# A change to a kernel

A Trainium2 kernel in Tile for eight cores. Each change is traced through the code before it is run; then its result is given, and at the end why.

## The inputs

From the reference program:

~~~python
D_MODEL = 1024
BATCH = 1
SEQ = 512
DEPTH = 1
CHUNK = 64
Q_BLOCK = 128
FOX_HEADS = D_MODEL // 128
FOX_HD = 64
FOX_W = FOX_HEADS * FOX_HD
ML_HEADS = 4
ML_HD = D_MODEL // 8
ML_W = ML_HEADS * ML_HD
CONV_K = 4
N_MEM = 256
X_HEADS = 4
X_HD = D_MODEL // X_HEADS
D_FF = 4 * D_MODEL
N_BRANCH = 2
EPS = 1e-6
SPLIT_SIZES = (FOX_W, FOX_W, FOX_W, FOX_HEADS,
               2 * ML_W, ML_W, ML_W, ML_HEADS, ML_HEADS,
               N_BRANCH * D_MODEL)
IN_WIDTH = sum(SPLIT_SIZES)
SPLIT_POINTS = tuple(int(s) for s in np.cumsum(SPLIT_SIZES)[:-1])
kernel_name = "hybrid_fox_mlstm_gated_trunk"
_drawn_inputs = setup_float32
def setup_float32(seed: int = 0) -> dict:
    key = jax.random.key(0)
    ks = jax.random.split(key, 32)
    f32 = jnp.float32
    def nrm(k, shape, fan_in):
        return jax.random.normal(k, shape, f32) * (fan_in ** -0.5)
    def gain(k, shape):
        return 1.0 + 0.02 * jax.random.normal(k, shape, f32)
    return {
        "x": jax.random.normal(ks[0], (BATCH, SEQ, D_MODEL), f32),
        "mem": jax.random.normal(ks[1], (BATCH, N_MEM, D_MODEL), f32),
        "norm_mix": gain(ks[2], (DEPTH, D_MODEL)),
        "norm_xattn": gain(ks[3], (DEPTH, D_MODEL)),
        "norm_mem": gain(ks[4], (DEPTH, D_MODEL)),
        "norm_mlp": gain(ks[5], (DEPTH, D_MODEL)),
        "w_in": nrm(ks[6], (DEPTH, D_MODEL, IN_WIDTH), D_MODEL),
        "b_fox_f": jax.random.uniform(ks[7], (DEPTH, FOX_HEADS), f32, 2.0, 5.0),
        "b_mlstm_i": 0.1 * jax.random.normal(ks[8], (DEPTH, ML_HEADS), f32),
        "b_mlstm_f": jax.random.uniform(ks[9], (DEPTH, ML_HEADS), f32, 3.0, 6.0),
        "b_gate": 0.01 * jax.random.normal(ks[10], (DEPTH, N_BRANCH * D_MODEL), f32),
        "conv_w": nrm(ks[11], (DEPTH, CONV_K, 2 * ML_W), CONV_K),
        "conv_b": 0.01 * jax.random.normal(ks[12], (DEPTH, 2 * ML_W), f32),
        "mlstm_norm": gain(ks[13], (DEPTH, ML_W)),
        "w_up_fox": nrm(ks[14], (DEPTH, FOX_W, D_MODEL), FOX_W),
        "w_up_mlstm": nrm(ks[15], (DEPTH, ML_W, D_MODEL), ML_W),
        "w_mix_out": nrm(ks[16], (DEPTH, D_MODEL, D_MODEL), D_MODEL),
        "w_xq": nrm(ks[17], (DEPTH, D_MODEL, D_MODEL), D_MODEL),
        "w_xkv": nrm(ks[18], (DEPTH, D_MODEL, 2 * D_MODEL), D_MODEL),
        "w_xo": nrm(ks[19], (DEPTH, D_MODEL, D_MODEL), D_MODEL),
        "w_mlp_in": nrm(ks[20], (DEPTH, D_MODEL, D_FF), D_MODEL),
        "w_mlp_out": nrm(ks[21], (DEPTH, D_FF, D_MODEL), D_FF),
        "norm_final": gain(ks[22], (D_MODEL,)),
    }
def setup_float32(seed=0):
    import zlib
    import numpy as np
    out = dict(_drawn_inputs(seed))
    spreads = {}
    factors = {'norm_mix': 4.647,
     'norm_xattn': 8.0,
     'norm_mem': 8.0,
     'norm_mlp': 9.179,
     'b_mlstm_i': 64.0,
     'b_gate': 8.0,
     'conv_b': 24.327,
     'mlstm_norm': 8.0,
     'norm_final': 22.46}
    for name, (base, spread) in spreads.items():
        noise = np.random.default_rng([zlib.crc32(name.encode()), seed]).standard_normal(out[name].shape)
        drawn = base * np.exp(spread * noise) if base else spread * noise
        out[name] = __import__('jax').numpy.asarray(drawn.astype(out[name].dtype))
    for name, factor in factors.items():
        out[name] = (out[name] * factor).astype(out[name].dtype)
    return out
def setup_inputs():
    return {k: jnp.asarray(v).astype(jnp.bfloat16) for k, v in setup_float32(0).items()}
~~~

## The kernel

This version passes the check below. Parts that the changes do not touch are left out, as marked.

~~~python
from concourse import mybir
import concourse.bass as bass
BF = mybir.dt.bfloat16
F16 = mybir.dt.float16
F32 = mybir.dt.float32
AF = mybir.ActivationFunctionType
ALU = mybir.AluOpType
AX = mybir.AxisListType
G8 = [list(range(8))]
ALL = ("core_a", "core_b", "hbm")
def input_shard_spec():
    return {
        "b_fox_f": (None, ALL),
        "b_mlstm_i": (None, ("core_a", "core_b")),
        "b_mlstm_f": (None, ("core_a", "core_b")),
        "b_gate": (None, ALL),
        "mlstm_norm": (None, ALL),
        "w_mlp_in": (None, None, ALL),
        "w_mlp_out": (None, ALL, None),
        "w_xq": (None, "hbm", ("core_a", "core_b")),
        "w_xo": (None, ("core_a", "core_b"), "hbm"),
    }
def kernel(tc, ins, outs):
# ... lines 24 to 29 left out
    with ExitStack() as es:
        cst = es.enter_context(tc.tile_pool(name="cst", bufs=1))
        big = es.enter_context(tc.tile_pool(name="big", bufs=1))
        wk = es.enter_context(tc.tile_pool(name="wk", bufs=2))
        ps = es.enter_context(tc.tile_pool(name="ps", bufs=1, space=bass.MemoryType.PSUM))
        def pt_(shape, dt, name, tag, bufs):
            return ps.tile(list(shape), dt, name=name, tag=tag, bufs=bufs)
        def pj(shape=(128, 512), dt=F32, name="pj"):
            return pt_(shape, dt, name, "pj", 2)
        def at(shape=(128, 512), dt=F32, name="at"):
            return pt_(shape, dt, name, "at", 2)
        def tp(shape, dt, name="tp"):
            return pt_(shape, dt, name, "tp", 2)
        def sm(shape, dt=F32, name="sm"):
            return pt_(shape, dt, name, "sm", 1)
        def nm(shape=(128, 512), dt=F32, name="nm"):
            return pt_(shape, dt, name, "nm", 1)
        nc.scalar.preload_act_table_set("natural_log_exp_and_others")
        xt = [big.tile([128, 1024], BF, name=f"x{j}") for j in range(4)]
        pra = cst.tile([8, 128], BF, name="pra")
# ... lines 50 to 55 left out
        wqk = big.tile([128, 8, 128], BF, name="wqk")
        wmqk = big.tile([128, 2, 8, 128], BF, name="wmqk", tag="wmqk")
        wmq, wmk = wmqk[:, 0], wmqk[:, 1]
        NV = 3 + 64 + 128 + 64
        wv = big.tile([128, 8, NV], BF, name="wv", tag="wv")
        wg = big.tile([128, 8, 256], BF, name="wg", tag="wg")
        def win(dst, off, n):
            nc.sync.dma_start(out=dst, in_=w_in[:, :, bass.ds(off, n)])
        win(wv[:, :, 0:1], 1536 + pid, 1)
        win(wv[:, :, 1:2], 3596 + head, 1)
        win(wv[:, :, 2:3], 3592 + head, 1)
        win(wv[:, :, 3:67], 1024 + pid * 64, 64)
        win(wv[:, :, 67:131], 2568 + pid * 64, 64)
        win(wv[:, :, 131:195], 2632 + head * 256 - pid * 64, 64)
        win(wv[:, :, 195:259], 3080 + pid * 64, 64)
        mt = [big.tile([128, 1024], BF, name=f"m{j}") for j in range(2)]
        for j in range(2):
            nc.sync.dma_start(out=mt[j][:], in_=mem[j * 128:(j + 1) * 128, :])
        win(wmq, 1544 + head * 128, 128)
        win(wmk, 2056 + head * 128, 128)
        win(wqk[:, :, 0:64], pid * 64, 64)
        win(wqk[:, :, 64:128], 512 + pid * 64, 64)
        def const(shape, dt, val, name, eng=None):
            t = cst.tile(shape, dt, name=name)
            (eng or nc.gpsimd).memset(t[:], val)
            return t
        def ident(dt, name):
            t = const([128, 128], dt, 0.0, name)
            nc.gpsimd.affine_select(out=t[:], in_=t[:], compare_op=ALU.not_equal, fill=1.0, base=0, pattern=[[-1, 128]], channel_multiplier=1)
            return t
        id16 = ident(F16, "id16")
        idb = ident(BF, "idb")
        prc = cst.tile([8, 128], BF, name="prc")
        prb = cst.tile([48, 128], BF, name="prb")
        gpid = nc.gpsimd.partition_id()
        ghead = gpid // 2
        nc.gpsimd.dma_start(out=prc[0:4, :], in_=ins["conv_w"][0][:, bass.ds(ghead * 128, 128)])
        nc.gpsimd.dma_start(out=prc[4:8, :], in_=ins["conv_w"][0][:, bass.ds(512 + ghead * 128, 128)])
        zrow = const([1, 512], BF, 0.0, "zrow", nc.vector)
        def zero_bank(t):
            nc.tensor.matmul(t[:], lhsT=zrow[:, 0:128], rhs=zrow[:], start=True, stop=False, skip_group_check=True)
        eps = const([128, 1], F32, 1e-6, "eps", nc.vector)
        eps256 = const([128, 1], F32, 256e-6, "eps256", nc.vector)
        leps = const([128, 1], F32, -13.815510557964274, "leps", nc.vector)
        ones_f = const([128, 1], F32, 1.0, "ones_f", nc.vector)
        onesh = const([128, 128], F16, 1.0, "onesh", nc.vector)
        onesb = const([128, 128], BF, 1.0, "onesb", nc.vector)
        onesr = const([1, 512], BF, 1.0, "onesr", nc.vector)
        nhalf = const([128, 4], F32, -0.5, "nhalf", nc.vector)
        gb = cst.tile([128, 3], BF, name="gb")
# ... lines 106 to 110 left out
        cb = cst.tile([1, 256], BF, name="cb")
# ... lines 112 to 115 left out
        pmask = const([128, 128], F32, 0.0, "pmask")
        nc.gpsimd.affine_select(out=pmask[:], in_=pmask[:], compare_op=ALU.is_ge, fill=1e4, base=0, pattern=[[1, 128]], channel_multiplier=-1)
        idf = ident(F32, "idf")
        zero_f = const([128, 1], F32, 0.0, "zero_f")
        gn = cst.tile([128, 64], BF, name="gn")
        gnh = cst.tile([128, 64], F32, name="gnh")
        nc.gpsimd.dma_start(out=gn[:], in_=ins["mlstm_norm"][:, :].to_broadcast([128, 64]))
        qT = big.tile([128, 512], F16, name="qT")
        kT = big.tile([128, 512], F16, name="kT")
        nc.gpsimd.memset(qT[64:128, :], 0.0)
        nc.gpsimd.memset(qT[64:65, :], 1.0)
        nc.gpsimd.memset(qT[96:97, :], 1.0)
        vml = big.tile([128, 4, 129], F16, name="vml")
        nc.gpsimd.memset(vml[:, :, 128:129], 1.0)
        for i, n in enumerate(["norm_xattn", "norm_mem", "norm_mlp"]):
            nc.gpsimd.dma_start(out=prb[i * 8:(i + 1) * 8, :], in_=ins[n][0].rearrange("(k p) -> k p", p=128))
        nc.gpsimd.dma_start(out=prb[24:32, :], in_=ins["norm_final"][:].rearrange("(k p) -> k p", p=128))
        nc.gpsimd.dma_start(out=prb[32:34, :], in_=ins["b_gate"][0].rearrange("(k p) -> k p", p=128))
        wxkv = big.tile([128, 2, 8, 256], BF, name="wxkv")
        wxk, wxv = wxkv[:, 0], wxkv[:, 1]
        wxq = big.tile([128, 4, 256], BF, name="wxq")
        wxo = big.tile([128, 2, 512], BF, name="wxo")
        xkv = ins["w_xkv"][0].rearrange("(k p) n -> p k n", p=128)
        nc.sync.dma_start(out=wxk, in_=xkv[:, :, bass.ds(head * 256, 256)])
        nc.sync.dma_start(out=wxq[:], in_=ins["w_xq"][0].rearrange("(k p) n -> p k n", p=128))
        win(wg[:], 3600 + pid * 256, 256)
        nc.sync.dma_start(out=wxv, in_=xkv[:, :, bass.ds(1024 + head * 256, 256)])
        nc.sync.dma_start(out=wxo[:], in_=ins["w_xo"][0].rearrange("(k p) n -> p k n", p=128))
        xo_n = big.tile([64, 1024], BF, name="xo_n")
        nc.sync.dma_start(out=xo_n[:], in_=x[bass.ds(pid * 64, 64), :])
        wup = big.tile([128, 8, 1024], BF, name="wup")
        nc.sync.dma_start(out=wup[0:64], in_=ins["w_up_fox"][0].rearrange("(r p) n -> p r n", p=64))
        nc.sync.dma_start(out=wup[64:128], in_=ins["w_up_mlstm"][0].rearrange("(r p) n -> p r n", p=64))
        wmix = big.tile([128, 8, 1024], BF, name="wmix")
        nc.sync.dma_start(out=wmix[:], in_=ins["w_mix_out"][0].rearrange("(k p) n -> p k n", p=128))
        w1 = big.tile([128, 8, 512], BF, name="w1")
        w2 = big.tile([128, 4, 1024], BF, name="w2")
        nc.sync.dma_start(out=w1[:], in_=ins["w_mlp_in"][0].rearrange("(k p) n -> p k n", p=128))
        nc.sync.dma_start(out=w2[:], in_=ins["w_mlp_out"][0].rearrange("(k p) n -> p k n", p=128))
        par = cst.tile([128, 16], F32, name="par")
# ... lines 156 to 162 left out
        dg = cst.tile([128, 8, 128], F16, name="dg")
        xT = big.tile([128, 8, 512], F16, name="xT")
        ssq = cst.tile([128, 4], F32, name="ssq")
        for j, t in enumerate(xt):
            if j % 2 == 0:
                jk = wk.tile([128, 1024], BF, name="jk", tag="jka", bufs=1)
                nc.scalar.activation(out=jk[:], in_=t[:], func=AF.Square, accum_out=ssq[:, j:j + 1])
            else:
                jk = wk.tile([128, 1024], BF, name="jk", tag="jkv", bufs=1)
                nc.vector.scalar_tensor_tensor(out=jk[:], in0=t[:], scalar=1.0, in1=t[:], op0=ALU.mult, op1=ALU.mult, accum_out=ssq[:, j:j + 1])
            rr = wk.tile([128, 1], F32, name="rr", tag="rrx", bufs=4)
            nc.scalar.activation(out=rr[:], in_=ssq[:, j:j + 1], func=AF.Ln, scale=1.0 / 1024, bias=eps[:])
            nc.scalar.activation(out=rr[:], in_=rr[:], func=AF.Exp, scale=-0.5)
            xr = wk.tile([128, 1024], F16, name="xr", tag="xr")
# ... lines 177 to 183 left out
        vfx = big.tile([128, 4, 64], F16, name="vfx")
        zn = big.tile([128, 2, 4], F32, name="zn")
        src = big.tile([128, 2, 4], F32, name="src")
        ig = big.tile([128, 2, 4], F32, name="ig")
        nc.vector.memset(ig[:, 0, :], 0.0)
        mo = big.tile([128, 4, 64], F32, name="mo")
        mog = big.tile([128, 4, 64], F32, name="mog")
# ... lines 191 to 199 left out
        ab = big.tile([128, 2, 4], F32, name="ab")
# ... lines 201 to 204 left out
        shl = big.tile([128, 2, 2, 4], F16, name="shl")
# ... lines 206 to 209 left out
        zrow = const([1, 512], BF, 0.0, "zrow", nc.vector)
        def zero_bank(t):
            nc.tensor.matmul(t[:], lhsT=zrow[:, 0:128], rhs=zrow[:], start=True, stop=False, skip_group_check=True)
        cols = sm([128, 3, 4], name="cols")
# ... lines 214 to 218 left out
        am = big.tile([128, 2, 4], F32, name="am")
        nc.vector.tensor_tensor(out=am[:], in0=cols[:, 0:2, :], in1=ig[:], op=ALU.add)
        ahl = big.tile([128, 2, 2, 4], F16, name="ahl")
# ... lines 222 to 227 left out
        Mb = big.tile([128, 512], F32, name="Mb", tag="x1")
        nc.vector.tensor_tensor_scan(Mb[:], a[:], zero_f[:].to_broadcast([128, 512]), 0.0, ALU.max, ALU.max)
        nc.vector.tensor_scalar(out=gnh[:], in0=gn[:], scalar1=0.5, scalar2=None, op0=ALU.mult)
        zc = cst.tile([128, 1], F32, name="zc")
        nc.vector.tensor_scalar(out=zc[:], in0=src[:, 0, 0:1], scalar1=0.0, scalar2=None, op0=ALU.mult)
        nc.scalar.activation(out=mo[:], in_=mo[:], func=AF.Tanh, scale=0.5, bias=zc[:])
        nc.vector.scalar_tensor_tensor(out=mog[:], in0=mo[:], scalar=1.0, in1=gnh[:].unsqueeze(1).to_broadcast([128, 4, 64]), op0=ALU.add, op1=ALU.mult)
        qkT = []
        us = []
        for name, w, o in (("mq", wmq, 0), ("mk", wmk, 4)):
            p = pj(name="p" + name)
            for k in range(8):
                nc.tensor.matmul(p[:], lhsT=w[:, k, :], rhs=xT[:, k, :], start=(k == 0), stop=(k == 7))
            u = big.tile([128, 515], F16, name="u" + name)
            nc.gpsimd.memset(u[:, 0:3], 0.0)
            nc.scalar.copy(out=u[:, 3:515], in_=p[:])
            us.append(u)
        pab = cst.tile([128, 48], F32, name="pab")
        prt2 = pj([128, 34], BF, "prt2")
        nc.tensor.transpose(prt2[:], prb[0:34, :], idb[0:34, 0:34])
        nc.vector.tensor_copy(out=pab[:, 0:34], in_=prt2[:])
        g_xa, g_mem, g_mlp, g_fin = (pab[:, i * 8:(i + 1) * 8] for i in range(4))
        hbg = cst.tile([128, 2], F32, name="hbg")
        nc.vector.tensor_scalar(out=hbg[:], in0=pab[:, 32:34], scalar1=0.5, scalar2=None, op0=ALU.mult)
        mT = big.tile([128, 8, 256], F16, name="mT")
        ssm = cst.tile([128, 2], F32, name="ssm")
        for j, t in enumerate(mt):
            jk = wk.tile([128, 1024], BF, name="jk", tag="jka", bufs=1)
            nc.scalar.activation(out=jk[:], in_=t[:], func=AF.Square, accum_out=ssm[:, j:j + 1])
        nc.vector.tensor_scalar(out=ssm[:], in0=ssm[:], scalar1=1.0 / 1024, scalar2=1e-6, op0=ALU.mult, op1=ALU.add)
        nc.gpsimd.tensor_tensor(out=ssm[:], in0=ssm[:], in1=nhalf[:, 0:2], op=ALU.pow)
        for j, t in enumerate(mt):
            xr = wk.tile([128, 1024], F16, name="xr", tag="xr")
            nc.vector.tensor_scalar(out=xr[:], in0=t[:], scalar1=ssm[:, j:j + 1], scalar2=None, op0=ALU.mult)
            p = pj([128, 8, 128], F16, "xtp")
            for k in range(8):
                nc.tensor.transpose(p[:, k, :], xr[:, k * 128:(k + 1) * 128], id16[:])
            for q_ in range(2):
                nc.vector.tensor_tensor(out=mT[:, q_ * 4:q_ * 4 + 4, j * 128:(j + 1) * 128], in0=p[:, q_ * 4:q_ * 4 + 4, :], in1=g_mem[:, q_ * 4:q_ * 4 + 4].unsqueeze(2).to_broadcast([128, 4, 128]), op=ALU.mult)
        p = pj(name="pqk")
        for k in range(8):
            nc.tensor.matmul(p[:], lhsT=wqk[:, k, :], rhs=xT[:, k, :], start=(k == 0), stop=(k == 7))
        nc.scalar.activation(out=qT[0:64, :], in_=p[0:64, :], func=AF.Copy, scale=0.125)
        nc.scalar.copy(out=kT[0:64, :], in_=p[64:128, :])
        c = pj(name="cbc")
        for i in range(4):
            for v in range(2):
                nc.tensor.matmul(c[64 + v * 32:96 + v * 32, i * 128:(i + 1) * 128], lhsT=ahl[:, v, 0, i:i + 1].to_broadcast([128, 32]), rhs=id16[:], start=True, stop=True, skip_group_check=True)
        nc.vector.tensor_copy(out=kT[64:128, :], in_=c[64:128, :])
        for u, o in zip(us, (0, 4)):
            name = "mq" if o == 0 else "mk"
            c = tp([128, 512], F32, "c" + name)
            nc.tensor.matmul(c[:], lhsT=cb[:, o * 32:o * 32 + 128], rhs=onesr[:], start=True, stop=False)
            for t in range(4):
                nc.tensor.matmul(c[:], lhsT=dg[:, o + t, :], rhs=u[:, t:t + 512], start=False, stop=(t == 3))
            e = wk.tile([128, 512], F32, name="esil", tag="esil")
            nc.scalar.activation(out=e[:], in_=c[:], func=AF.Tanh, scale=0.5, bias=zc[:])
            r = big.tile([128, 512], F16, name="s" + name)
            nc.vector.scalar_tensor_tensor(out=r[:], in0=e[:], scalar=1.0, in1=c[:], op0=ALU.add, op1=ALU.mult)
            qkT.append(r)
        mqT, mkT = qkT
        for i in range(4):
            nc.tensor.matmul(cols[:, 2, i:i + 1], lhsT=Mb[0:1, i * 128:(i + 1) * 128], rhs=ones_f[0:1, 0:1], start=False, stop=True, skip_group_check=True)
        fl = big.tile([128, 4], F32, name="fl")
        nc.vector.tensor_tensor(out=fl[:], in0=am[:, 1], in1=ig[:, 1], op=ALU.subtract)
        nc.vector.tensor_tensor(out=fl[:], in0=fl[:], in1=cols[:, 2], op=ALU.subtract)
        nc.vector.tensor_scalar(out=fl[:], in0=fl[:], scalar1=40.0, scalar2=None, op0=ALU.min)
        nc.scalar.activation(out=fl[:], in_=fl[:], func=AF.Exp, scale=2.0, bias=leps[:])
        od = sm([128, 512], name="od")
        den = od[:, 256:260]
        zero_bank(od)
        rsum = big.tile([128, 4], F32, name="rsum")
        for j in range(4):
# ... lines 301 to 304 left out
            mx = wk.tile([128, 1], F32, name="mx")
            nc.vector.tensor_reduce(out=mx[:], in_=s[:, 0:n], axis=AX.X, op=ALU.max, negate=True)
            pr = wk.tile([128, 512], F16, name="pr")
# ... lines 308 to 311 left out
            pts = wk.tile([128, 4, 128], F16, name="pts")
# ... lines 313 to 318 left out
        Md = big.tile([128, 4, 128], F32, name="Md")
# ... lines 320 to 322 left out
        W = []
        for i in range(4):
# ... lines 325 to 327 left out
            w = big.tile([128, n], F16, name=f"W{i}")
            sc = 0.25 * 128 ** -0.5
            if i < 3:
                Eo = wk.tile([128, 384], F32, name="Eo", tag="Eo")
# ... lines 332 to 340 left out
        yn = big.tile([128, 4, 128], F16, name="yn")
        d = big.tile([128, 4], F32, name="den")
        ssn = big.tile([128, 4], F32, name="ssn")
        for j in range(4):
            jk2 = wk.tile([128, 128], BF, name="jk2")
# ... lines 346 to 355 left out
        yT = big.tile([128, 512], F16, name="yT")
# ... lines 357 to 360 left out
        gS = big.tile([128, 2, 512], F16, name="gS")
        with tc.manual_schedule(engines={mybir.EngineType.Activation}):
# ... lines 363 to 368 left out
        kTm = big.tile([128, 2, 256], F16, name="kTm")
        vTm = big.tile([128, 2, 256], BF, name="vTm")
        wqT = big.tile([128, 2, 512], BF, name="wqT")
        def kv(wt, dst):
            p = pj((128, 2, 256), name="pkv")
            for b in range(2):
                for k in range(8):
                    nc.tensor.matmul(p[:, b, :], lhsT=wt[:, k, b * 128:(b + 1) * 128], rhs=mT[:, k, :], start=(k == 0), stop=(k == 7))
            nc.scalar.copy(out=dst[:], in_=p[:])
# ... lines 378 to 383 left out
        aS = big.tile([128, 4, 256], F16, name="aS")
        for kk in range(2):
# ... lines 386 to 392 left out
        voS = big.tile([128, 2, 512], BF, name="voS")
# ... lines 394 to 401 left out
        h0 = big.tile([128, 512], F32, name="h0", tag="x2")
        nc.vector.tensor_copy(out=h0[:], in_=pxo[:].rearrange("p k f -> p (k f)"))
        Aall = big.tile([128, 8, 1024], F16, name="Aall", tag="Aall")
        VOall = big.tile([128, 8, 1024], BF, name="VOall", tag="VOall")
        gA = big.tile([128, 8, 2, 64], F16, name="gA")
        yA = big.tile([128, 8, 64], F16, name="yA")
# ... lines 408 to 417 left out
        H = (slice(0, 256), slice(256, 512))
# ... lines 419 to 422 left out
        t1 = big.tile([128, 512], F32, name="t1", tag="x0")
        t2 = big.tile([128, 512], F32, name="t2", tag="x1")
        mg = big.tile([128, 512], F16, name="mg")
# ... lines 426 to 436 left out
        for hf in range(2):
            for m in range(8):
                for k in range(hf * 4, hf * 4 + 4):
                    nc.tensor.matmul(ph[:, m * 64:(m + 1) * 64], lhsT=wmix[:, k, m * 128:(m + 1) * 128], rhs=mg[:, k * 64:(k + 1) * 64], start=False, stop=(k == 7), skip_group_check=True)
        h1 = big.tile([128, 512], F32, name="h1", tag="m0")
        hn = big.tile([128, 8, 64], F16, name="hn")
        sq = big.tile([128, 512], BF, name="sq1", tag="sq")
        def bc3(ap, n, f):
            return ap.unsqueeze(2).to_broadcast([128, n, f])
        def v3(ap):
            return ap.rearrange("p (k f) -> p k f", f=64)
        for hf in range(2):
            s_ = H[hf]
            nc.vector.scalar_tensor_tensor(out=h1[:, s_], in0=ph[:, s_], scalar=0.5, in1=h0[:, s_], op0=ALU.mult, op1=ALU.add)
            nc.vector.tensor_tensor(out=hn[:, hf * 4:hf * 4 + 4, :], in0=v3(h1[:, s_]), in1=bc3(g_xa[:, hf * 4:hf * 4 + 4], 4, 64), op=ALU.mult)
            nc.scalar.activation(out=sq[:, s_], in_=h1[:, s_], func=AF.Square)
        pl = at(name="pl")
        Av = Aall[:].rearrange("p (h j) (k m) -> p h j k m", j=2, k=4)
        pls = sm([128, 1], name="pls")
        for a_ in range(2):
            for k in range(8):
                for hh in range(2):
                    nc.tensor.matmul(pl[hh * 64:(hh + 1) * 64, a_ * 256:(a_ + 1) * 256], lhsT=hn[:, k, :], rhs=Av[:, 2 * hh + a_, k // 4, k % 4, :], start=(k == 0), stop=(k == 7), skip_group_check=True)
            if a_ == 0:
                for k in range(8):
                    for hh in range(2):
                        nc.tensor.matmul(pls[hh * 64:(hh + 1) * 64, :], lhsT=sq[:, k * 64:(k + 1) * 64], rhs=onesb[:, 0:1], start=(k == 0), stop=(k == 7), skip_group_check=True)
        r1 = big.tile([128, 1], F32, name="r1")
        nc.scalar.activation(out=r1[:], in_=pls[:], func=AF.Ln, scale=256.0 / 1024, bias=eps256[:])
        nc.scalar.activation(out=r1[:], in_=r1[:], func=AF.Exp, scale=-0.5)
        mx = big.tile([128, 2], F32, name="mxx")
        pe = big.tile([128, 512], F16, name="pe", tag="x3")
        pb = big.tile([128, 512], BF, name="pb")
        smx = big.tile([128, 2], F32, name="smx")
        PT = big.tile([128, 4, 128], BF, name="PT")
        for a_ in range(2):
            s_ = H[a_]
            o_ = slice(a_, a_ + 1)
            nc.vector.tensor_reduce(out=mx[:, o_], in_=pl[:, s_], axis=AX.X, op=ALU.max, negate=True)
            nc.vector.tensor_tensor(out=mx[:, o_], in0=mx[:, o_], in1=r1[:], op=ALU.mult)
            nc.scalar.activation(out=pe[:, s_], in_=pl[:, s_], func=AF.Exp, scale=r1[:], bias=mx[:, o_], accum_out=smx[:, o_])
            nc.vector.reciprocal(out=smx[:, o_], in_=smx[:, o_])
            nc.vector.tensor_scalar(out=pb[:, s_], in0=pe[:, s_], scalar1=smx[:, o_], scalar2=None, op0=ALU.mult)
            ppt = tp([128, 2, 128], BF, "ppt")
            for i in range(2):
                nc.tensor.transpose(ppt[:, i, :], pb[:, (a_ * 2 + i) * 128:(a_ * 2 + i + 1) * 128], idb[:])
            nc.vector.tensor_copy(out=PT[:, a_ * 2:a_ * 2 + 2, :], in_=ppt[:])
        VOv = VOall[:].rearrange("p (h j) (b d) -> p h j b d", j=2, b=2)
        po = nm(name="po")
        zero_bank(po)
        for a_ in range(2):
            for m in range(8):
                for hh in range(2):
                    for b in range(2):
                        nc.tensor.matmul(po[:, m * 64:(m + 1) * 64], lhsT=VOv[:, 2 * hh + a_, m // 4, b, (m % 4) * 128:(m % 4 + 1) * 128], rhs=PT[:, a_ * 2 + b, hh * 64:(hh + 1) * 64], start=False, stop=(a_ + hh + b == 3), skip_group_check=True)
        h2 = big.tile([128, 512], F32, name="h2", tag="m1")
        hn2 = big.tile([128, 8, 64], BF, name="hn2")
        sq = big.tile([128, 512], BF, name="sq2", tag="sq")
        for hf in range(2):
            s_ = H[hf]
            nc.vector.tensor_tensor(out=h2[:, s_], in0=po[:, s_], in1=h1[:, s_], op=ALU.add)
            nc.vector.tensor_tensor(out=hn2[:, hf * 4:hf * 4 + 4, :], in0=v3(h2[:, s_]), in1=bc3(g_mlp[:, hf * 4:hf * 4 + 4], 4, 64), op=ALU.mult)
            nc.scalar.activation(out=sq[:, s_], in_=h2[:, s_], func=AF.Square)
        hA = [big.tile([128, 8, 256], BF, name=f"hA{c}", tag="wxkv" if c == 0 else "wmqk") for c in range(2)]
        hv = [hA[c][:].rearrange("p r (k t f) -> p t k r f", k=4, t=2) for c in range(2)]
        aT = [big.tile([128, 4, 256], BF, name=f"aT{t}", tag="mT" if t == 0 else "m0") for t in range(2)]
        oS = [big.tile([128, 8, 8, 32], BF, name=f"oS{t}", tag="xT" if t == 0 else "oS1") for t in range(2)]
        oA = [big.tile([128, 8, 256], BF, name=f"oA{t}", tag="wv" if t == 0 else "wg") for t in range(2)]
        yG = [big.tile([32, 8, 1024], BF, name=f"yG{t}", tag="wup" if t == 0 else "wmix") for t in range(2)]
        r2 = big.tile([128, 64], F32, name="r2")
        r2v = r2[:].rearrange("p (t f) -> p t f", t=2)
        h2v = h2[:].rearrange("p (k t f) -> p t k f", t=2, f=32)
        outv = out[0].rearrange("(r t p) n -> t p r n", t=2, p=32)
        def part1(t):
            p1 = [pj((128, 2, 8, 32), name="p1"), at((128, 2, 8, 32), name="p1")]
            for f in range(4):
                for kk in range(8):
                    nc.tensor.matmul(p1[f // 2][:, f % 2], lhsT=w1[:, kk, f * 128:(f + 1) * 128], rhs=hv[kk // 4][:, t, kk % 4], start=(kk == 0), stop=(kk == 7))
                if f % 2 == 1:
                    pv_ = p1[f // 2][:].rearrange("p a r f -> p a (r f)")
                    rl = wk.tile([128, 2, 256], F32, name="rl", tag="esil")
                    nc.scalar.activation(out=rl[:], in_=pv_, func=AF.Relu)
                    nc.vector.tensor_tensor(out=aT[t][:, f - 1:f + 1, :], in0=rl[:], in1=pv_, op=ALU.mult)
        def part2(t):
            for mm in range(4):
                p = tp((128, 2, 8, 32), F32, name="p2")
                for m in range(2):
                    for f in range(4):
                        nc.tensor.matmul(p[:, m].rearrange("p r f -> p (r f)"), lhsT=w2[:, f, (mm * 2 + m) * 128:(mm * 2 + m + 1) * 128], rhs=aT[t][:, f, :], start=(f == 0), stop=(f == 3))
                dst = oS[t][:, :, mm * 2:mm * 2 + 2, :].rearrange("p r m f -> p m r f")
                if mm % 2 == 0:
                    nc.scalar.copy(out=dst, in_=p[:])
                else:
                    nc.vector.tensor_copy(out=dst, in_=p[:])
        def finish(t):
            ored = nm((128, 8, 32), name="ored")
            for r in range(8):
                nc.tensor.matmul(ored[:].rearrange("p k f -> p (k f)"), lhsT=idb[:], rhs=oA[t][:, r, :], start=(r == 0), stop=(r == 7))
            h3 = big.tile([128, 8, 32], F32, name="h3", tag=f"x{t}")
            hg = big.tile([128, 8, 32], F32, name="hg", tag=f"x{2 + t}")
            sq = wk.tile([128, 8, 32], BF, name="sq3")
            nc.vector.tensor_tensor(out=h3[:], in0=ored[:], in1=r2v[:, t].unsqueeze(1).to_broadcast([128, 8, 32]), op=ALU.mult)
            nc.vector.tensor_tensor(out=h3[:], in0=h3[:], in1=h2v[:, t], op=ALU.add)
            nc.scalar.activation(out=sq[:], in_=h3[:], func=AF.Square)
            nc.vector.tensor_tensor(out=hg[:], in0=h3[:], in1=bc3(g_fin, 8, 32), op=ALU.mult)
            prr = sm([32, 1], name="prr")
            for k in range(8):
                nc.tensor.matmul(prr[:], lhsT=sq[:, k, :], rhs=onesb[:, 0:1], start=(k == 0), stop=(k == 7))
            pyo = [(pj if c == 0 else at)((32, 512), name="pyo") for c in range(2)]
            for k in range(8):
                nc.tensor.transpose(pyo[k // 4][:, (k % 4) * 128:(k % 4 + 1) * 128], hg[:, k, :], idf[:])
            r3 = wk.tile([32, 1], F32, name="r3")
            nc.scalar.activation(out=r3[:], in_=prr[:], func=AF.Ln, scale=1.0 / 1024, bias=eps[0:32, :])
            nc.scalar.activation(out=r3[:], in_=r3[:], func=AF.Exp, scale=-0.5)
            yR = big.tile([32, 1024], BF, name=f"yR{t}")
            nc.vector.tensor_scalar(out=yR[:, 0:512], in0=pyo[0][:], scalar1=r3[:], scalar2=None, op0=ALU.mult)
            nc.scalar.activation(out=yR[:, 512:1024], in_=pyo[1][:], func=AF.Copy, scale=r3[:])
            return yR
        with tc.collective(replica_groups=G8, shared_outs=[t_[:] for t_ in hA + oA + yG], sems=6) as cc:
            def send(i, dst, s_, **kw):
                inc = cc.remote_dma_broadcast_einops(dst, s_, remote_sem=cc.sems[i], **kw)
                cc.wait_inc(cc.sems[i], inc, acquire=[dst])
            def send_o(t):
                send(2 + t, oA[t][:], oS[t][:].rearrange("p s m f -> p s (m f)"), rearrange="R p S f -> S p R f")
            def send_y(t, yR):
                send(4 + t, yG[t][:], yR[:], repeat="R p f -> S p R f")
                nc.sync.dma_start(out=outv[t], in_=yG[t][:])
            for c in range(2):
                send(c, hA[c][:], hn2[:, c * 4:c * 4 + 4, :].rearrange("p k f -> p (k f)"), repeat="R p f -> S p R f")
            pq = sm([128, 64], name="pq")
            for k in range(8):
                nc.tensor.matmul(pq[:], lhsT=onesb[:], rhs=sq[:, k * 64:(k + 1) * 64], start=(k == 0), stop=(k == 7))
            nc.vector.tensor_scalar(out=r2[:], in0=pq[:], scalar1=1.0 / 1024, scalar2=1e-6, op0=ALU.mult, op1=ALU.add)
            nc.vector.reciprocal(out=r2[:], in_=r2[:])
            part1(0)
            part2(0)
            send_o(0)
            part1(1)
            y0 = finish(0)
            part2(1)
            send_o(1)
            send_y(0, y0)
            send_y(1, finish(1))
~~~

## The check

Each version is built for the chip and then run in the instruction-level simulator with its race detector on. The run must end, and the outputs must be finite and agree with the reference within bounds. A version can fail by a data race, a semaphore race, a deadlock, NaN or inf, wrong values, a read of memory that it has not written, or a refusal by the build. The simulator fills memory that was never written with NaN and refuses most reads of bytes that still belong to an earlier tile. Tile gives a tile its slot at its first write; tiles of one tag take their slots in the order in which the code first writes them, while other ready work may be reordered; a deadlock over slots is found when the kernel is built.

## Change 1, to the kernel above

~~~diff
--- before.py
+++ after.py
@@ -68,6 +68,11 @@
         win(wv[:, :, 67:131], 2568 + pid * 64, 64)
         win(wv[:, :, 131:195], 2632 + head * 256 - pid * 64, 64)
         win(wv[:, :, 195:259], 3080 + pid * 64, 64)
+        prb = cst.tile([48, 128], BF, name="prb")
+        for i, n in enumerate(["norm_xattn", "norm_mem", "norm_mlp"]):
+            nc.sync.dma_start(out=prb[i * 8:(i + 1) * 8, :], in_=ins[n][0].rearrange("(k p) -> k p", p=128))
+        nc.sync.dma_start(out=prb[24:32, :], in_=ins["norm_final"][:].rearrange("(k p) -> k p", p=128))
+        nc.sync.dma_start(out=prb[32:34, :], in_=ins["b_gate"][0].rearrange("(k p) -> k p", p=128))
         mt = [big.tile([128, 1024], BF, name=f"m{j}") for j in range(2)]
         for j in range(2):
             nc.sync.dma_start(out=mt[j][:], in_=mem[j * 128:(j + 1) * 128, :])
@@ -86,7 +91,6 @@
         id16 = ident(F16, "id16")
         idb = ident(BF, "idb")
         prc = cst.tile([8, 128], BF, name="prc")
-        prb = cst.tile([48, 128], BF, name="prb")
         gpid = nc.gpsimd.partition_id()
         ghead = gpid // 2
         nc.gpsimd.dma_start(out=prc[0:4, :], in_=ins["conv_w"][0][:, bass.ds(ghead * 128, 128)])
@@ -127,10 +131,6 @@
         nc.gpsimd.memset(qT[96:97, :], 1.0)
         vml = big.tile([128, 4, 129], F16, name="vml")
         nc.gpsimd.memset(vml[:, :, 128:129], 1.0)
-        for i, n in enumerate(["norm_xattn", "norm_mem", "norm_mlp"]):
-            nc.gpsimd.dma_start(out=prb[i * 8:(i + 1) * 8, :], in_=ins[n][0].rearrange("(k p) -> k p", p=128))
-        nc.gpsimd.dma_start(out=prb[24:32, :], in_=ins["norm_final"][:].rearrange("(k p) -> k p", p=128))
-        nc.gpsimd.dma_start(out=prb[32:34, :], in_=ins["b_gate"][0].rearrange("(k p) -> k p", p=128))
         wxkv = big.tile([128, 2, 8, 256], BF, name="wxkv")
         wxk, wxv = wxkv[:, 0], wxkv[:, 1]
         wxq = big.tile([128, 4, 256], BF, name="wxq")
@@ -242,28 +242,6 @@
             nc.gpsimd.memset(u[:, 0:3], 0.0)
             nc.scalar.copy(out=u[:, 3:515], in_=p[:])
             us.append(u)
-        pab = cst.tile([128, 48], F32, name="pab")
-        prt2 = pj([128, 34], BF, "prt2")
-        nc.tensor.transpose(prt2[:], prb[0:34, :], idb[0:34, 0:34])
-        nc.vector.tensor_copy(out=pab[:, 0:34], in_=prt2[:])
-        g_xa, g_mem, g_mlp, g_fin = (pab[:, i * 8:(i + 1) * 8] for i in range(4))
-        hbg = cst.tile([128, 2], F32, name="hbg")
-        nc.vector.tensor_scalar(out=hbg[:], in0=pab[:, 32:34], scalar1=0.5, scalar2=None, op0=ALU.mult)
-        mT = big.tile([128, 8, 256], F16, name="mT")
-        ssm = cst.tile([128, 2], F32, name="ssm")
-        for j, t in enumerate(mt):
-            jk = wk.tile([128, 1024], BF, name="jk", tag="jka", bufs=1)
-            nc.scalar.activation(out=jk[:], in_=t[:], func=AF.Square, accum_out=ssm[:, j:j + 1])
-        nc.vector.tensor_scalar(out=ssm[:], in0=ssm[:], scalar1=1.0 / 1024, scalar2=1e-6, op0=ALU.mult, op1=ALU.add)
-        nc.gpsimd.tensor_tensor(out=ssm[:], in0=ssm[:], in1=nhalf[:, 0:2], op=ALU.pow)
-        for j, t in enumerate(mt):
-            xr = wk.tile([128, 1024], F16, name="xr", tag="xr")
-            nc.vector.tensor_scalar(out=xr[:], in0=t[:], scalar1=ssm[:, j:j + 1], scalar2=None, op0=ALU.mult)
-            p = pj([128, 8, 128], F16, "xtp")
-            for k in range(8):
-                nc.tensor.transpose(p[:, k, :], xr[:, k * 128:(k + 1) * 128], id16[:])
-            for q_ in range(2):
-                nc.vector.tensor_tensor(out=mT[:, q_ * 4:q_ * 4 + 4, j * 128:(j + 1) * 128], in0=p[:, q_ * 4:q_ * 4 + 4, :], in1=g_mem[:, q_ * 4:q_ * 4 + 4].unsqueeze(2).to_broadcast([128, 4, 128]), op=ALU.mult)
         p = pj(name="pqk")
         for k in range(8):
             nc.tensor.matmul(p[:], lhsT=wqk[:, k, :], rhs=xT[:, k, :], start=(k == 0), stop=(k == 7))
@@ -286,6 +264,28 @@
             nc.vector.scalar_tensor_tensor(out=r[:], in0=e[:], scalar=1.0, in1=c[:], op0=ALU.add, op1=ALU.mult)
             qkT.append(r)
         mqT, mkT = qkT
+        pab = cst.tile([128, 48], F32, name="pab")
+        prt2 = pj([128, 34], BF, "prt2")
+        nc.tensor.transpose(prt2[:], prb[0:34, :], idb[0:34, 0:34])
+        nc.vector.tensor_copy(out=pab[:, 0:34], in_=prt2[:])
+        g_xa, g_mem, g_mlp, g_fin = (pab[:, i * 8:(i + 1) * 8] for i in range(4))
+        hbg = cst.tile([128, 2], F32, name="hbg")
+        nc.vector.tensor_scalar(out=hbg[:], in0=pab[:, 32:34], scalar1=0.5, scalar2=None, op0=ALU.mult)
+        mT = big.tile([128, 8, 256], F16, name="mT")
+        ssm = cst.tile([128, 2], F32, name="ssm")
+        for j, t in enumerate(mt):
+            jk = wk.tile([128, 1024], BF, name="jk", tag="jka", bufs=1)
+            nc.scalar.activation(out=jk[:], in_=t[:], func=AF.Square, accum_out=ssm[:, j:j + 1])
+        nc.vector.tensor_scalar(out=ssm[:], in0=ssm[:], scalar1=1.0 / 1024, scalar2=1e-6, op0=ALU.mult, op1=ALU.add)
+        nc.gpsimd.tensor_tensor(out=ssm[:], in0=ssm[:], in1=nhalf[:, 0:2], op=ALU.pow)
+        for j, t in enumerate(mt):
+            xr = wk.tile([128, 1024], F16, name="xr", tag="xr")
+            nc.vector.tensor_scalar(out=xr[:], in0=t[:], scalar1=ssm[:, j:j + 1], scalar2=None, op0=ALU.mult)
+            p = pj([128, 8, 128], F16, "xtp")
+            for k in range(8):
+                nc.tensor.transpose(p[:, k, :], xr[:, k * 128:(k + 1) * 128], id16[:])
+            for q_ in range(2):
+                nc.vector.tensor_tensor(out=mT[:, q_ * 4:q_ * 4 + 4, j * 128:(j + 1) * 128], in0=p[:, q_ * 4:q_ * 4 + 4, :], in1=g_mem[:, q_ * 4:q_ * 4 + 4].unsqueeze(2).to_broadcast([128, 4, 128]), op=ALU.mult)
         for i in range(4):
             nc.tensor.matmul(cols[:, 2, i:i + 1], lhsT=Mb[0:1, i * 128:(i + 1) * 128], rhs=ones_f[0:1, 0:1], start=False, stop=True, skip_group_check=True)
         fl = big.tile([128, 4], F32, name="fl")
@@ -450,17 +450,20 @@
             nc.vector.scalar_tensor_tensor(out=h1[:, s_], in0=ph[:, s_], scalar=0.5, in1=h0[:, s_], op0=ALU.mult, op1=ALU.add)
             nc.vector.tensor_tensor(out=hn[:, hf * 4:hf * 4 + 4, :], in0=v3(h1[:, s_]), in1=bc3(g_xa[:, hf * 4:hf * 4 + 4], 4, 64), op=ALU.mult)
             nc.scalar.activation(out=sq[:, s_], in_=h1[:, s_], func=AF.Square)
-        pl = at(name="pl")
+        pl = [at((128, 256), name="pl") for _ in range(2)]
         Av = Aall[:].rearrange("p (h j) (k m) -> p h j k m", j=2, k=4)
         pls = sm([128, 1], name="pls")
         for a_ in range(2):
             for k in range(8):
                 for hh in range(2):
-                    nc.tensor.matmul(pl[hh * 64:(hh + 1) * 64, a_ * 256:(a_ + 1) * 256], lhsT=hn[:, k, :], rhs=Av[:, 2 * hh + a_, k // 4, k % 4, :], start=(k == 0), stop=(k == 7), skip_group_check=True)
+                    nc.tensor.matmul(pl[a_][hh * 64:(hh + 1) * 64, :], lhsT=hn[:, k, :], rhs=Av[:, 2 * hh + a_, k // 4, k % 4, :], start=(k == 0), stop=(k == 7), skip_group_check=True)
             if a_ == 0:
                 for k in range(8):
                     for hh in range(2):
                         nc.tensor.matmul(pls[hh * 64:(hh + 1) * 64, :], lhsT=sq[:, k * 64:(k + 1) * 64], rhs=onesb[:, 0:1], start=(k == 0), stop=(k == 7), skip_group_check=True)
+        warm = pj(name="warm")
+        for i in range(4):
+            nc.tensor.matmul(warm[:], lhsT=hn[:, 0:2, :], rhs=Aall[:, 0, 0:512], start=True, stop=True)
         r1 = big.tile([128, 1], F32, name="r1")
         nc.scalar.activation(out=r1[:], in_=pls[:], func=AF.Ln, scale=256.0 / 1024, bias=eps256[:])
         nc.scalar.activation(out=r1[:], in_=r1[:], func=AF.Exp, scale=-0.5)
@@ -472,9 +475,9 @@
         for a_ in range(2):
             s_ = H[a_]
             o_ = slice(a_, a_ + 1)
-            nc.vector.tensor_reduce(out=mx[:, o_], in_=pl[:, s_], axis=AX.X, op=ALU.max, negate=True)
+            nc.vector.tensor_reduce(out=mx[:, o_], in_=pl[a_][:], axis=AX.X, op=ALU.max, negate=True)
             nc.vector.tensor_tensor(out=mx[:, o_], in0=mx[:, o_], in1=r1[:], op=ALU.mult)
-            nc.scalar.activation(out=pe[:, s_], in_=pl[:, s_], func=AF.Exp, scale=r1[:], bias=mx[:, o_], accum_out=smx[:, o_])
+            nc.scalar.activation(out=pe[:, s_], in_=pl[a_][:], func=AF.Exp, scale=r1[:], bias=mx[:, o_], accum_out=smx[:, o_])
             nc.vector.reciprocal(out=smx[:, o_], in_=smx[:, o_])
             nc.vector.tensor_scalar(out=pb[:, s_], in0=pe[:, s_], scalar1=smx[:, o_], scalar2=None, op0=ALU.mult)
             ppt = tp([128, 2, 128], BF, "ppt")
@@ -502,23 +505,23 @@
         aT = [big.tile([128, 4, 256], BF, name=f"aT{t}", tag="mT" if t == 0 else "m0") for t in range(2)]
         oS = [big.tile([128, 8, 8, 32], BF, name=f"oS{t}", tag="xT" if t == 0 else "oS1") for t in range(2)]
         oA = [big.tile([128, 8, 256], BF, name=f"oA{t}", tag="wv" if t == 0 else "wg") for t in range(2)]
-        yG = [big.tile([32, 8, 1024], BF, name=f"yG{t}", tag="wup" if t == 0 else "wmix") for t in range(2)]
+        yG = [big.tile([128, 8, 256], BF, name=f"yG{t}", tag="wup" if t == 0 else "wmix") for t in range(2)]
         r2 = big.tile([128, 64], F32, name="r2")
         r2v = r2[:].rearrange("p (t f) -> p t f", t=2)
         h2v = h2[:].rearrange("p (k t f) -> p t k f", t=2, f=32)
-        outv = out[0].rearrange("(r t p) n -> t p r n", t=2, p=32)
-        def part1(t):
-            p1 = [pj((128, 2, 8, 32), name="p1"), at((128, 2, 8, 32), name="p1")]
-            for f in range(4):
+        outv = out[0].rearrange("(r t p) (q n) -> t q p r n", t=2, p=32, q=4)
+        p1 = [[(pj if h == 0 else at)((128, 2, 8, 32), name="p1") for h in range(2)] for t in range(2)]
+        def part1(t, h):
+            for a_ in range(2):
+                f = 2 * h + a_
                 for kk in range(8):
-                    nc.tensor.matmul(p1[f // 2][:, f % 2], lhsT=w1[:, kk, f * 128:(f + 1) * 128], rhs=hv[kk // 4][:, t, kk % 4], start=(kk == 0), stop=(kk == 7))
-                if f % 2 == 1:
-                    pv_ = p1[f // 2][:].rearrange("p a r f -> p a (r f)")
-                    rl = wk.tile([128, 2, 256], F32, name="rl", tag="esil")
-                    nc.scalar.activation(out=rl[:], in_=pv_, func=AF.Relu)
-                    nc.vector.tensor_tensor(out=aT[t][:, f - 1:f + 1, :], in0=rl[:], in1=pv_, op=ALU.mult)
-        def part2(t):
-            for mm in range(4):
+                    nc.tensor.matmul(p1[t][h][:, a_], lhsT=w1[:, kk, f * 128:(f + 1) * 128], rhs=hv[kk // 4][:, t, kk % 4], start=(kk == 0), stop=(kk == 7))
+            pv_ = p1[t][h][:].rearrange("p a r f -> p a (r f)")
+            rl = wk.tile([128, 2, 256], F32, name="rl", tag="esil")
+            nc.scalar.activation(out=rl[:], in_=pv_, func=AF.Relu)
+            nc.vector.tensor_tensor(out=aT[t][:, 2 * h:2 * h + 2, :], in0=rl[:], in1=pv_, op=ALU.mult)
+        def part2(t, h):
+            for mm in (2 * h, 2 * h + 1):
                 p = tp((128, 2, 8, 32), F32, name="p2")
                 for m in range(2):
                     for f in range(4):
@@ -528,7 +531,7 @@
                     nc.scalar.copy(out=dst, in_=p[:])
                 else:
                     nc.vector.tensor_copy(out=dst, in_=p[:])
-        def finish(t):
+        def sum_o(t):
             ored = nm((128, 8, 32), name="ored")
             for r in range(8):
                 nc.tensor.matmul(ored[:].rearrange("p k f -> p (k f)"), lhsT=idb[:], rhs=oA[t][:, r, :], start=(r == 0), stop=(r == 7))
@@ -539,18 +542,20 @@
             nc.vector.tensor_tensor(out=h3[:], in0=h3[:], in1=h2v[:, t], op=ALU.add)
             nc.scalar.activation(out=sq[:], in_=h3[:], func=AF.Square)
             nc.vector.tensor_tensor(out=hg[:], in0=h3[:], in1=bc3(g_fin, 8, 32), op=ALU.mult)
-            prr = sm([32, 1], name="prr")
-            for k in range(8):
-                nc.tensor.matmul(prr[:], lhsT=sq[:, k, :], rhs=onesb[:, 0:1], start=(k == 0), stop=(k == 7))
-            pyo = [(pj if c == 0 else at)((32, 512), name="pyo") for c in range(2)]
-            for k in range(8):
-                nc.tensor.transpose(pyo[k // 4][:, (k % 4) * 128:(k % 4 + 1) * 128], hg[:, k, :], idf[:])
-            r3 = wk.tile([32, 1], F32, name="r3")
-            nc.scalar.activation(out=r3[:], in_=prr[:], func=AF.Ln, scale=1.0 / 1024, bias=eps[0:32, :])
+            return hg, sq
+        def finish(t, hg, sq):
+            prr = sm([128, 1], name="prr")
+            for k in range(8):
+                nc.tensor.matmul(prr[:], lhsT=sq[:, k, :].unsqueeze(1).to_broadcast([128, 4, 32]), rhs=onesb[:, 0:1], start=(k == 0), stop=(k == 7))
+            pyo = pj((128, 256), name="pyo")
+            for k in range(8):
+                q_ = k // 2
+                nc.tensor.transpose(pyo[q_ * 32:(q_ + 1) * 32, (k % 2) * 128:(k % 2 + 1) * 128], hg[:, k, :], idf[:])
+            r3 = wk.tile([128, 1], F32, name="r3")
+            nc.scalar.activation(out=r3[:], in_=prr[:], func=AF.Ln, scale=1.0 / 1024, bias=eps[:])
             nc.scalar.activation(out=r3[:], in_=r3[:], func=AF.Exp, scale=-0.5)
-            yR = big.tile([32, 1024], BF, name=f"yR{t}")
-            nc.vector.tensor_scalar(out=yR[:, 0:512], in0=pyo[0][:], scalar1=r3[:], scalar2=None, op0=ALU.mult)
-            nc.scalar.activation(out=yR[:, 512:1024], in_=pyo[1][:], func=AF.Copy, scale=r3[:])
+            yR = big.tile([128, 256], BF, name=f"yR{t}")
+            nc.vector.tensor_scalar(out=yR[:], in0=pyo[:], scalar1=r3[:], scalar2=None, op0=ALU.mult)
             return yR
         with tc.collective(replica_groups=G8, shared_outs=[t_[:] for t_ in hA + oA + yG], sems=6) as cc:
             def send(i, dst, s_, **kw):
@@ -560,7 +565,8 @@
                 send(2 + t, oA[t][:], oS[t][:].rearrange("p s m f -> p s (m f)"), rearrange="R p S f -> S p R f")
             def send_y(t, yR):
                 send(4 + t, yG[t][:], yR[:], repeat="R p f -> S p R f")
-                nc.sync.dma_start(out=outv[t], in_=yG[t][:])
+                for q_ in range(4):
+                    nc.sync.dma_start(out=outv[t, q_], in_=yG[t][q_ * 32:(q_ + 1) * 32])
             for c in range(2):
                 send(c, hA[c][:], hn2[:, c * 4:c * 4 + 4, :].rearrange("p k f -> p (k f)"), repeat="R p f -> S p R f")
             pq = sm([128, 64], name="pq")
@@ -568,12 +574,21 @@
                 nc.tensor.matmul(pq[:], lhsT=onesb[:], rhs=sq[:, k * 64:(k + 1) * 64], start=(k == 0), stop=(k == 7))
             nc.vector.tensor_scalar(out=r2[:], in0=pq[:], scalar1=1.0 / 1024, scalar2=1e-6, op0=ALU.mult, op1=ALU.add)
             nc.vector.reciprocal(out=r2[:], in_=r2[:])
-            part1(0)
-            part2(0)
-            send_o(0)
-            part1(1)
-            y0 = finish(0)
-            part2(1)
-            send_o(1)
-            send_y(0, y0)
-            send_y(1, finish(1))
+            warm = tp((128, 512), F32, "warm")
+            for i in range(5):
+                nc.tensor.matmul(warm[:], lhsT=onesb[:], rhs=sq[:], start=True, stop=True)
+            with tc.manual_schedule(engines={mybir.EngineType.PE}):
+                part1(0, 0)
+                part1(0, 1)
+                part1(1, 0)
+                part2(0, 0)
+                part2(0, 1)
+                send_o(0)
+                part1(1, 1)
+                f0 = sum_o(0)
+                part2(1, 0)
+                y0 = finish(0, *f0)
+                part2(1, 1)
+                send_o(1)
+                send_y(0, y0)
+                send_y(1, finish(1, *sum_o(1)))
~~~

### Trace

1. The hunks, in order.
   - Hunk 1: `prb` (cst) is created before `mt`; its five loads move from `nc.gpsimd` to `nc.sync`.
   - Hunks 2 and 3: the old `prb` creation and the old loads go.
   - Hunks 4 and 5: the block `pab`, `prt2`, `hbg`, `mT`, `ssm` (tags pj, jka, xr) moves below `mqT, mkT = qkT`.
   - Hunks 6 and 7: `pl` becomes two `at` tiles of [128, 256]; four unread matmuls write a `pj` tile `warm`.
   - Hunk 8: `yG` becomes [128, 8, 256] in tags wup and wmix; `outv` gains `q`; four `p1` tiles are made outside `part1`, and `part1` and `part2` are halved.
   - Hunks 9 and 10: `finish` splits into `sum_o` and `finish`; `prr` is [128, 1], one `pyo` is [128, 256], and `yR` is [128, 256].
   - Hunk 11: the output store becomes four DMAs.
   - Hunk 12: five unread matmuls write a `tp` tile, and a PE manual schedule has a new call order.

2. `prb` loads. The norms are not in the shard spec, so each is 1024 long and gives `(k p) -> k p` = [8, 128]. Rows 0..7, 8..15, 16..23 and 24..31 are filled. `b_gate` is sharded over eight, 2048 / 8 = 256, giving [2, 128] for rows 32..33. The transpose reads `prb[0:34, :]`, so every byte read is written. Inputs and tile are both bf16, so no cast is asked of the sync queue; the Trainium skill's DMA page restricts casts and accumulates to GpSimd, and neither occurs. `prb` carries the same name and is defined once. Closed.

3. Is any result of the moved block read before its new place? Old and new place are separated only by printed code: pqk, `qT`, `kT`, `cbc`, and the conv loop with `cb`, `dg`, `us`, `zc`. None names `pab`, `g_*`, `hbg`, `mT` or `ssm`. The first printed use of `mT` is in `kv`, and of `g_xa` at `hn`, both later. Closed by that list.

4. Slots in the moved block. The pj order is now pmq, pmk, pqk, cbc, prt2, xtp, xtp. With two slots, each tile from pqk on needs an earlier one read out: pmq and pmk are copied into `u`, pqk into `qT` and `kT`, and cbc into `kT`. Each reader stands above the next taker. `m0` and `m1` are taken again only by `h1` and `h2`, after the `mt` reads. `xr` keeps readers before the next writer, and nobody reads `jka`. The loop variables `p`, `c` and `t` are rebound before each printed use. Closed.

5. `pl`. There are two `at` slots, and both tiles live until their Exp. For a_ = 0 the matmuls write `pl[0][0:64]` and `pl[0][64:128]`, k = 0..7, start at k = 0. The two halves are different quadrants, so the start of one does not clear bits of the other. For a_ = 1, `pl[1]` is another bank. The readers use `pl[a_][:]`, [128, 256], against `pe[:, s_]` of 256 columns. Later takers of `at` are `p1[0][1]` and `p1[1][1]`, which need the reads of `pl[0]` and `pl[1]`. Those reads depend on `r1` and `pls`, not on later tiles. Earlier `at` users are partly in lines left out; the two `pl` tiles need those released by readers that precede. Closed on the printed lines.

6. The first `warm`. `lhsT=hn[:, 0:2, :]` is [128, 2, 64], 128 contiguous fp16 columns; `rhs` is 512 fp16 columns; the output is [128, 512] F32, one bank. `hn` is fully written in the hf loop and `Aall` has already been read by `pl`. Nobody reads the bank, so its release follows the last matmul. The next pj writers are `p1[0][0]` and `p1[1][0]`. Repeated writes share one engine, where the skill states that matmuls complete in order. Closed.

7. `yG` and output. The slot needs 8 × 256 × 2 = 4 KiB where 16 KiB is held. `repeat="R p f -> S p R f"` takes [128, 256] to [128, 8, 256], exactly the shapes of the `hA` sends. `outv[t, q_]` is [32, 8, 256]; the source `yG[t][q_ * 32:(q_ + 1) * 32]` is [32, 8, 256], with partitions from dim 0 alone. The q_ = 0, 1, 2, 3 stores hit disjoint 256-column ranges of `out`. Closed.

8. Index check of `pyo`. k = 0: partitions 0:32, columns 0:128. k = 3: q_ = 1, partitions 32:64, columns 128:256, that is features 256 + 128 = 384 = 3·128. k = 7: partitions 96:128, columns 128:256, features 896..1023. This agrees with `(q n)`. Each transpose has stationary `hg[:, k, :]` of 32 columns and F32 output, starting at 0/32/64/96, which the skill's TensorE page allows as column tiles. Does k = 1 disturb k = 0? A start clears bits and not data, and the columns are disjoint. All eight use one row tile, so they do not form the row-tile collision. The skill does not name a rule against an fp32 transpose at a column tile. This keeps a small doubt about the builder.

9. `prr`. `sq[:, k, :].unsqueeze(1).to_broadcast([128, 4, 32])` gives 128 stationary columns, four copies of the 32 tokens. Output partition 32q + p holds token p's sum, which is what `pyo` row 32q + p needs. Partition dim 0 steps one row, and the step-0 dim lies in the free direction. `eps[:]` and `r3` are now 128 high. The scale and the division by 1024 are unchanged. Whether a three-dimensional stationary pattern is accepted has no text against it; the product is 128. A small doubt remains here too.

10. `part1` and `part2`. h = 0 covers f = 0, 1 and writes `aT[:, 0:2]`; h = 1 covers f = 2, 3 and writes `aT[:, 2:4]`. `part2(t, 0)` has mm = 0, 1 and `part2(t, 1)` has mm = 2, 3. Each reads all four f, and both part1 halves of t precede both part2 halves: for t = 0 directly; for t = 1, `part1(1, 0)` and `part1(1, 1)` precede `part2(1, 0)`. Two groups in one `p1` bank run one after the other, so the second start clears bits of a completed group only. `aT[1]` takes m0 after `h1`, whose last read is in `h2`. Closed.

11. Deadlock under the fixed PE order. pj: warm, p1[0][0], p1[1][0], pyo 0, pyo 1; pyo 0 needs p1[0][0] read by Relu and the multiply, both before it. at: p1[0][1], p1[1][1]. tp: ppt, ppt, warm, then eight p2, each emptied by a copy into `oS`. nm: po, ored 0, ored 1. sm: pls, pq, prr 0, prr 1; pq is read into `r2`, which does not wait on the block. `sq3` has two slots. The esil users have their readers beside them. No taker waits on a later PE instruction.

12. Across cores: `sum_o(0)` waits for everyone's `send_o(0)`, which needs only `part2(0, *)`, earlier on every core. `sum_o(1)` needs `send_o(1)`, after `part2(1, 1)`. `finish(0)` depends on `sum_o(0)` only. All cores share one order, so no cycle. Semaphores 0..5 are each used once, as sems=6. Closed.

13. The second `warm`: `onesb` [128, 128] and `sq` (`sq2`, both halves written) are bf16, and the output is one bank, unread. `sum_o` binds its own local `sq`, so the outer name still means `sq2` for pq and warm. PSUM tags still total 2 + 2 + 2 + 1 + 1 = 8 banks. Closed.

14. Weighing. No data or slot fault was found. The riskiest new accesses are the fp32 transposes into quadrants and the broadcast stationary of `prr`; the former is closed on indices by `pyo[q_ * 32:(q_ + 1) * 32, ...]` and on position by the allowed starts. The remaining doubt is a builder refusal of those operands. A pass is expected.

Verdict before the run: it passes the check (chance of passing: 84 in 100).

### Result

The version was refused by the build.

~~~text
AssertionError: matmul: the stationary operand (lhsT) lowers to [[256, 128], [0, 4], [1, 32]], which must be a [K, M] pattern with exactly one free dimension (got 3 dims including the partition dim); slice or rearrange lhsT so its free dims merge (the compiler back end: "RHS AP can only have one free dimension")
~~~

## Trying a fix

Step 9 of the trace named the operand and left its form as a doubt. `[256, 128]` is the partition dim of `sq`, with rows of 8 × 32; `[0, 4]` is the broadcast and `[1, 32]` the tokens of one `k`. A step of 0 with count 4 cannot merge with a run of 32, so two free dims remain. The product 128 does not help. A repair has to fill all 128 partitions of `prr` from a stationary operand with one free dim. Since `pyo` keeps token p at partition 32q + p, four groups, one for each 32-partition output slice, with `lhsT=sq[:, k, :]`, supply that without a new tile or a copy. Other printed stationary operands of the change do merge: `hn[:, 0:2, :]` is 128 adjacent elements, and `hg[:, k, :]` has one free dim.

~~~diff
--- before.py
+++ after.py
@@ -546,6 +546,7 @@
         def finish(t, hg, sq):
             prr = sm([128, 1], name="prr")
-            for k in range(8):
-                nc.tensor.matmul(prr[:], lhsT=sq[:, k, :].unsqueeze(1).to_broadcast([128, 4, 32]), rhs=onesb[:, 0:1], start=(k == 0), stop=(k == 7))
+            for q_ in range(4):
+                for k in range(8):
+                    nc.tensor.matmul(prr[q_ * 32:(q_ + 1) * 32, :], lhsT=sq[:, k, :], rhs=onesb[:, 0:1], start=(k == 0), stop=(k == 7))
             pyo = pj((128, 256), name="pyo")
             for k in range(8):
~~~

Each stationary operand now lowers to a partition dim and one run of 32. The slices start at 0, 32, 64 and 96, and each `start` clears written-bits in its own quadrant only, with the groups run one after another. All 128 rows of `prr` are written before the Ln reads them, and no slot is added. The `pyo` transposes into quadrants and the four output stores stand behind the refused line, so a second refusal there is the main risk; a pass is likelier. Chance of passing: 82 in 100.

The patched version was refused by the build.

~~~text
(Matmult: I-1418)Source Kernel "test_kernel:timed_kernel"File "kernel.py",line 554 [INTERNAL_ERROR] [NCC_IBIR151] PSUM partition on transpose matrix multiplication outputs must be 0, got partition 32 instead! - Please open a support ticket at https:/issues/new. You may also be able to obtain more information using the 'XLA_IR_DEBUG' and 'XLA_HLO_DEBUG' environment variables.
~~~

### A second try, on top of the first

The first fault is gone: the message no longer names `lhsT`, and the refusal that it hid now shows. An fp32 transpose like this one must put its output at PSUM partition 0, and this one starts at 32. In `finish`, q_ = k // 2, so k = 0 and 1 write `pyo[0:32]`, and k = 2, the first with q_ = 1, starts at 32; k = 4 and 6 would start at 64 and 96. Hunk 10 set this off; step 8 had left it as a doubt. A repair must still fill row 32q + p, columns 128b on, from k = 2q + b. One transpose of 128 columns ordered (q, f) does so from partition 0. `hg` is written once and read only there, so storing it as [b, (q f)] gives each b one contiguous run. The other printed transposes write whole tiles or free-dim slices, from partition 0.

~~~diff
--- before.py
+++ after.py
@@ -537,10 +537,13 @@
                 nc.tensor.matmul(ored[:].rearrange("p k f -> p (k f)"), lhsT=idb[:], rhs=oA[t][:, r, :], start=(r == 0), stop=(r == 7))
             h3 = big.tile([128, 8, 32], F32, name="h3", tag=f"x{t}")
-            hg = big.tile([128, 8, 32], F32, name="hg", tag=f"x{2 + t}")
+            hg = big.tile([128, 2, 128], F32, name="hg", tag=f"x{2 + t}")
             sq = wk.tile([128, 8, 32], BF, name="sq3")
             nc.vector.tensor_tensor(out=h3[:], in0=ored[:], in1=r2v[:, t].unsqueeze(1).to_broadcast([128, 8, 32]), op=ALU.mult)
             nc.vector.tensor_tensor(out=h3[:], in0=h3[:], in1=h2v[:, t], op=ALU.add)
             nc.scalar.activation(out=sq[:], in_=h3[:], func=AF.Square)
-            nc.vector.tensor_tensor(out=hg[:], in0=h3[:], in1=bc3(g_fin, 8, 32), op=ALU.mult)
+            h3q = h3[:].rearrange("p (q b) f -> p b q f", b=2)
+            gfq = g_fin.rearrange("p (q b) -> p b q", b=2)
+            for b in range(2):
+                nc.vector.tensor_tensor(out=hg[:, b, :].rearrange("p (q f) -> p q f", f=32), in0=h3q[:, b], in1=bc3(gfq[:, b], 4, 32), op=ALU.mult)
             return hg, sq
         def finish(t, hg, sq):
@@ -550,7 +553,6 @@
                     nc.tensor.matmul(prr[q_ * 32:(q_ + 1) * 32, :], lhsT=sq[:, k, :], rhs=onesb[:, 0:1], start=(k == 0), stop=(k == 7))
             pyo = pj((128, 256), name="pyo")
-            for k in range(8):
-                q_ = k // 2
-                nc.tensor.transpose(pyo[q_ * 32:(q_ + 1) * 32, (k % 2) * 128:(k % 2 + 1) * 128], hg[:, k, :], idf[:])
+            for b in range(2):
+                nc.tensor.transpose(pyo[:, b * 128:(b + 1) * 128], hg[:, b, :], idf[:])
             r3 = wk.tile([128, 1], F32, name="r3")
             nc.scalar.activation(out=r3[:], in_=prr[:], func=AF.Ln, scale=1.0 / 1024, bias=eps[:])
~~~

Both transposes are now 128 by 128, start at partition 0 and have one free dim. Row 32q + p, column 128b + c, holds feature 256q + 128b + c of token p, which `outv` expects. `hg` keeps its 1 KiB per partition and its tag, and both halves are written before they are read. The new strided operands have at most two free dims. The risk left is in the column slices of `prr` and the new stores, should a later stage refuse them. Chance of passing: 85 in 100.

The patched version passed the check.

The run confirms that the build accepts `hg` in its new order, two whole-height transposes and the `prr` groups, and that the outputs agree; it was not run on a chip. Both faults are cured with no ordering added. Given up are the single `hg` multiply, now two, and the one set of 8 `prr` matmuls, now 32. No printed place needs the same mend. No run tested the `warm` or `pl` hunks alone.

## Why change 1 failed

Two rules decide the case, each given by a message of the build. First, a matmul's stationary operand is a [K, M] pattern with exactly one free dimension. Two free dims of more than one element each merge only when the outer step equals the inner step times the inner count, here 1 × 32 = 32; the broadcast's outer step of 0 does not meet that, and a total of 128 columns is not enough. Before the change `prr` was `sm([32, 1], name="prr")` and took `lhsT=sq[:, k, :]`, which has one free dim.

Second, the output of an fp32 transpose on TensorE, as `pyo`'s are, has to start at PSUM partition 0. An ordinary matmul is not held to that: `cbc` writes `c[64 + v * 32:96 + v * 32, ...]`, and the patched `prr` slices start at 32, 64 and 96 too. Before the change the two `pyo` tiles were 32 partitions high, and their transposes differed only in columns. The first refusal stopped the build before the second rule was tested.

On a chip. The build refuses this version, so no program exists and nothing reaches a chip.

The trace in hindsight. Step 9 worked out the right values for "four copies of the 32 tokens", then wrote that "the product is 128". It took the column count for the whole test and left the operand's legality as "a small doubt", without writing out its steps. `ahl[:, v, 0, i:i + 1].to_broadcast([128, 32])` in the passing kernel shows the contrast: its broadcast leaves one free dim with more than one element. Step 6 called the columns of `hn[:, 0:2, :]` contiguous, which is correct by the same test.

Step 8 got the indices right but carried the allowed starts 0/32/64/96 of a matmul's column tiles over to a transpose. Its "small doubt about the builder" came true in the first try's run, and the patched version no longer has those transposes. No printed transpose of the passing kernel starts its output off partition 0, which was a reason to give that doubt more weight.

Step 14 named both operands as the riskiest, yet called the transposes closed "on position by the allowed starts" and ranked a pass first. Step 4 has a slip that played no part: it says that `m0` and `m1` are taken again only by `h1` and `h2`, but `aT[1]` also takes `m0`, as step 10 says.

To carry over. When a change broadcasts or slices a matmul's stationary operand, write its [step, count] pairs and check that the free dims merge into one; a step-0 dim of count 4 in front of a step-1 dim of count 32 does not merge. When it moves an fp32 transpose's output, check that the output still starts at PSUM partition 0; a start that a matmul may use is no evidence for a transpose.
